# A change to a kernel

A Trainium2 kernel in raw Bass. Each change is traced through the code before it is run; then its result is given, and at the end why.

## The inputs

From the reference program:

~~~python
D_MODEL = 1024
BATCH = 1
SEQ = 512
DEPTH = 1
CHUNK = 64
EPS = 1e-6
D_RNN = 1024
RNN_BLOCKS = 8
RNN_BW = D_RNN // RNN_BLOCKS
CONV_W = 4
RG_C = 8.0
GLA_HEADS = 4
GLA_DK = 128
GLA_DV = 256
GLA_RANK = 16
GLA_TAU = 16.0
N_EXPERTS = 128
TOP_K = 8
D_EXPERT = 256
D_SHARED = 256
ROUTED_SCALE = 2.5
MOE_BLOCK = 64
IN_SPLITS = (D_RNN, D_RNN, GLA_HEADS * GLA_DK, GLA_HEADS * GLA_DK, GLA_HEADS * GLA_DV, GLA_HEADS * GLA_DV, GLA_RANK, D_MODEL, D_MODEL)
N_IN = 2 * D_RNN + 2 * GLA_HEADS * GLA_DK + 2 * GLA_HEADS * GLA_DV + GLA_RANK + 2 * D_MODEL
kernel_name = 'hybrid_rglru_gla_moe_adaln_encoder'
_drawn_inputs = setup_inputs
def setup_inputs(seed: int = 0) -> dict:
    key = jax.random.key(seed)
    ks = jax.random.split(key, 32)
    L, D = DEPTH, D_MODEL
    def nrm(k, shape, scale):
        return jax.random.normal(k, shape, jnp.float32) * scale
    def gain(k, shape):
        return 1.0 + 0.02 * jax.random.normal(k, shape, jnp.float32)
    a_pow = jax.random.uniform(ks[12], (L, D_RNN), jnp.float32, minval=0.9, maxval=0.999)
    a0 = a_pow ** (1.0 / RG_C)
    rg_lambda = jnp.log(a0) - jnp.log1p(-a0)
    return {
        'x': nrm(ks[0], (BATCH, SEQ, D), 1.0),
        'c': nrm(ks[1], (BATCH, D), 1.0),
        'ada_w': nrm(ks[2], (L, D, 6 * D), 0.5 * D ** -0.5),
        'ada_b': nrm(ks[3], (L, 6 * D), 0.02),
        'norm1_g': gain(ks[4], (L, D)),
        'w_in': nrm(ks[5], (L, D, N_IN), D ** -0.5),
        'conv_w': nrm(ks[6], (L, CONV_W, D_RNN), CONV_W ** -0.5),
        'conv_b': nrm(ks[7], (L, D_RNN), 0.02),
        'rg_wa': nrm(ks[8], (L, RNN_BLOCKS, RNN_BW, RNN_BW), RNN_BW ** -0.5),
        'rg_ba': nrm(ks[9], (L, D_RNN), 0.02),
        'rg_wx': nrm(ks[10], (L, RNN_BLOCKS, RNN_BW, RNN_BW), RNN_BW ** -0.5),
        'rg_bx': nrm(ks[11], (L, D_RNN), 0.02),
        'rg_lambda': rg_lambda,
        'gla_w_up': nrm(ks[13], (L, GLA_RANK, GLA_HEADS * GLA_DK), GLA_RANK ** -0.5),
        'gla_b_up': nrm(ks[14], (L, GLA_HEADS * GLA_DK), 0.02),
        'gla_norm_g': gain(ks[15], (L, GLA_HEADS, GLA_DV)),
        'w_branch_a': nrm(ks[16], (L, D_RNN, D), D_RNN ** -0.5),
        'w_branch_b': nrm(ks[17], (L, GLA_HEADS * GLA_DV, D), (GLA_HEADS * GLA_DV) ** -0.5),
        'w_out': nrm(ks[18], (L, D, D), D ** -0.5),
        'norm2_g': gain(ks[19], (L, D)),
        'router_w': nrm(ks[20], (L, D, N_EXPERTS), D ** -0.5),
        'router_b': nrm(ks[21], (L, N_EXPERTS), 0.01),
        'exp_w_gu': nrm(ks[22], (L, N_EXPERTS, D, 2 * D_EXPERT), D ** -0.5),
        'exp_w_down': nrm(ks[23], (L, N_EXPERTS, D_EXPERT, D), D_EXPERT ** -0.5),
        'shared_w_gu': nrm(ks[24], (L, D, 2 * D_SHARED), D ** -0.5),
        'shared_w_down': nrm(ks[25], (L, D_SHARED, D), D_SHARED ** -0.5),
        'final_g': gain(ks[26], (D,)),
    }
def setup_inputs(seed=0):
    import zlib
    import numpy as np
    out = dict(_drawn_inputs(seed))
    spreads = {}
    factors = {'norm1_g': 3.348,
     'rg_ba': 49.061,
     'rg_bx': 37.958,
     'gla_b_up': 7.915,
     'gla_norm_g': 22.325,
     'final_g': 7.63,
     'conv_b': 4.903,
     'norm2_g': 6.638,
     'router_b': 4.176}
    for name, (base, spread) in spreads.items():
        noise = np.random.default_rng([zlib.crc32(name.encode()), seed]).standard_normal(out[name].shape)
        drawn = base * np.exp(spread * noise) if base else spread * noise
        out[name] = __import__('jax').numpy.asarray(drawn.astype(out[name].dtype))
    for name, factor in factors.items():
        out[name] = (out[name] * factor).astype(out[name].dtype)
    return out
~~~

## The kernel

This version passes the check below. Parts that the changes do not touch are left out, as marked.

~~~python
from contextlib import ExitStack
import concourse.bass as bass
from concourse import mybir
ALU = mybir.AluOpType
ACT = mybir.ActivationFunctionType
F32 = mybir.dt.float32
F32R = mybir.dt.float32r
BF16 = mybir.dt.bfloat16
U32 = mybir.dt.uint32
AX_X = mybir.AxisListType.X
P = 128
T = 512
TT = T // P
D = 1024
KT = D // P
NC = 512
CHUNK = 64
NCHUNK = T // CHUNK
HEADS = 4
DK = 128
DV = 256
# ... lines 22 to 24 left out
RG_C = 8.0
EPS = 1e-6
# ... lines 27 to 40 stand in the diff
W_RX, W_RG, W_Q, W_K, W_V, W_OG, W_LR, W_GA, W_GB = 0, 1024, 2048, 2560, 3072, 4096, 5120, 5136, 6160
ADA_AFTER = {("yb", 0): (4, 5), ("ga", 0): (6,), ("ya", 0): (7,), ("ga", 1): (8, 9), ("out", 0): (10, 11)}
PIECES = 4
PK = KT // PIECES
# ... lines 45 to 86 left out
def layer_program(nc, x, c, ada_w, ada_b, norm1_g, w_in, conv_w, conv_b, rg_wa, rg_ba, rg_wx, rg_bx,
# ... lines 88 to 90 left out
    J = {name: n for n, (name, _) in enumerate(jobs)}
    emptied_by = [engine for _, engine in jobs]
    emptied_n = [emptied_by[:n + 1].count(emptied_by[n]) for n in range(len(jobs))]
    with ExitStack() as ctx:
        def sb(name, shape, dt=F32, where=ctx):
            return where.enter_context(nc.sbuf_tensor(name, shape, dt))
        def sem(name):
            return ctx.enter_context(nc.semaphore(name))
        psum = ctx.enter_context(nc.psum_tensor("psum", [P, BANKS, NC], F32))
        u2_dram = nc.dram_tensor("u2_rows", (T, D), F32, kind="Internal").ap()
        slot_dram = nc.dram_tensor("expert_rows", (TT * TILE_SLOTS + 2, D), F32, kind="Internal").ap()
# ... lines 102 to 106 left out
        iota_row = sb("iota_row", [P, P])
        block_start = sb("block_start", [P, TABLE])
# ... lines 109 to 111 left out
        rstd = sb("rstd", [P, 8])
        mods = sb("mods", [P, 8, NC])
# ... lines 114 to 124 stand in the diff
        scale_w = sb("scale_w", [P, 2, KT, NC], F32, scale_place)
        scale_place.close()
        w_hi = sb("w_hi", [P, SPLITS, PK, NC], F32R, mix)
        w_lo = sb("w_lo", [P, SPLITS, PK, NC], F32R, mix)
# ... lines 129 to 163 left out
        later = sb("later", [P, P], F32, mix)
        in_chunk = sb("in_chunk", [P, 2], F32, mix)
        state = tmp_tok[:, :, :].rearrange("p s (h v) -> p s h v", h=HEADS)
# ... lines 167 to 192 stand in the diff
        sel = sb("sel", [P, TT, E], F32, moe)
        slot = sb("slot", [P, TT, E], F32, moe)
        mask = sb("mask", [P, TT, E], F32, moe)
# ... lines 196 to 215 stand in the diff
        xg_more = router[:].rearrange("p k e -> p (k e)"), mods[:, 0:2].rearrange("p a n -> p (a n)")
# ... lines 217 to 227 stand in the diff
        dve_emptied = sem("dve_emptied")
        act_own = sem("act_own")
# ... lines 230 to 273 left out
        u2_out = [sem(f"u2_out{s}") for s in range(2)]
        fg_in = sem("fg_in")
# ... lines 276 to 284 left out
        rel_ready = sem("rel_ready")
        pick_ready = sem("pick_ready")
        idx_psum = sem("idx_psum")
        idx_ready = sem("idx_ready")
# ... lines 289 to 301 stand in the diff
        hT_ready = sem("hT_ready")
        y_psum = sem("y_psum")
# ... lines 304 to 310 stand in the diff
        w_ready = sem("w_ready")
# ... lines 312 to 314 left out
        slots_in = [[sem(f"slots_in{t}_{g}") for g in range(SUM_GROUPS)] for t in range(TT)]
# ... lines 316 to 318 left out
        def bank(name):
            return psum[:, J[name] % BANKS, :]
        def wait_job(eng, name):
            eng.wait_ge(job_done, J[name] + 1)
        def wait_emptied(eng, name):
            n = J[name]
            eng.wait_ge(act_emptied if emptied_by[n] == "act" else dve_emptied, emptied_n[n])
# ... lines 326 to 331 left out
            def settle(self):
                self.eng.wait_ge(self.s, self.n)
# ... lines 334 to 359 left out
        def split_hi(act, name, pieces=range(PIECES)):
# ... lines 361 to 370 left out
        def split_lo(dve, name, pieces=range(PIECES)):
            for p in pieces:
                at = place_of(name, p)
                dve.wait_ge(hi_ready, PIECES * S[name] + p + 1)
                dve.tensor_tensor(w_lo[:, at], raw(p), w_hi[:, at].bitcast(F32), ALU.subtract).then_inc(pieces_done, 1)
        expert_gu = exp_w_gu[0].rearrange("e (p k) f -> e p k f", k=KT)
        expert_dn = exp_w_down[0].rearrange("e (p j) n -> e p j n", j=2)
        slot_rows = [slot_dram[t * TILE_SLOTS:t * TILE_SLOTS + P * TOP_K].rearrange("(p r) d -> p r d", r=TOP_K) for t in range(TT)]
# ... lines 379 to 387 stand in the diff
        IDX = J["table"] % BANKS
        X0, GU, HT, Y0 = [(IDX + n) % BANKS for n in BANK_STEPS]
        moe_bank = lambda n: psum[:, n, :]
        def live_blocks(eng, ask=True):
            live_n = eng.value_load(live_count[0:1, 0:1], min_val=1, max_val=MOE_BLOCKS)
            with eng.Fori(0, SPANS) as span:
                with eng.If(live_n > span * (SPAN * UNROLL)):
                    with eng.Fori(0, SPAN) as group:
                        i = span * SPAN + group
                        for s in range(UNROLL):
                            b = i * UNROLL + s
                            if not ask:
                                yield i, s, b
                                continue
                            with eng.If(live_n > b):
                                yield i, s, b
                    eng.nop()
        block = ctx.enter_context(nc.Block())
        @block.sync
        def _(sp):
# ... lines 408 to 422 left out
            for n, (name, src) in enumerate(chunks):
                for p in range(PIECES):
                    if n:
                        sp.wait_ge(pieces_done, PIECES * (n - 1) + p + 1)
                    else:
# ... lines 428 to 474 stand in the diff
                if t == 3:
# ... lines 476 to 483 left out
        def _(pool):
            count = Own(pool, pool_own)
            def own(ins):
                count(ins)
                count.settle()
# ... lines 489 to 500 left out
            own(pool.affine_select(ident[:], ident[:], [[-1, P]], ALU.not_equal, 1.0, base=0, channel_multiplier=1))
            own(pool.affine_select(later[:], later[:], [[-1, P]], ALU.is_gt, 0.0, base=0, channel_multiplier=1))
            own(pool.affine_select(tri[:], tri[:], [[1, P]], ALU.is_gt, 0.0, base=0, channel_multiplier=-1))
            own(pool.memset(in_chunk[0:CHUNK, 0:1], 1.0))
            own(pool.memset(in_chunk[CHUNK:P, 1:2], 1.0))
            own(pool.iota(iota_row[:], [[1, P]], base=1, channel_multiplier=0, allow_small_or_imprecise_dtypes=True))
            own(pool.iota(block_start[:], [[P, TABLE]], base=0, channel_multiplier=0, allow_small_or_imprecise_dtypes=True))
            own(pool.memset(later[CHUNK:P, 0:CHUNK], 0.0))
            pool.nop().then_inc(consts_ready, 1)
            pool.wait_ge(row_sum, 3)
            pool.memset(wlr_lo.bitcast(F32), 0.0).then_inc(lr_zero, 1)
            wait_job(pool, ("out", 1, TT - 1))
            pool.memset(xg[:], 0.0).then_inc(xg_zero, 1)
            own(pool.iota(tok_cols[:, :, 0:1], [[0, TT], [0, 1]], base=0, channel_multiplier=1, allow_small_or_imprecise_dtypes=True))
            own(pool.iota(tok_cols[:, :, 1:2], [[P, TT], [0, 1]], base=-NO_ROW, channel_multiplier=0, allow_small_or_imprecise_dtypes=True))
            pool.nop().then_inc(xg_zero, 1)
# ... lines 517 to 535 left out
            def step(n):
                if not isinstance(n, int) or n > 0:
                    pool.wait_ge(step_done, n)
                pool.tensor_tensor(step_word[:], ones[0:1, 0:1], ones[0:1, 0:1], ALU.mult).then_inc(step_done, 1)
            def gather(n, s, at):
                pool.wait_ge(idx_ready, n + 1)
                step(at)
                pool.indirect_dma_start(rows_of(s), None, u2_dram, bass.IndirectOffsetOnAxis(row_idx[:, s], 0),
                                        bounds_check=T - 1, oob_is_err=False).then_inc(gathered[s], 16)
# ... lines 545 to 553 stand in the diff
                pool.indirect_dma_start(slot_dram, bass.IndirectOffsetOnAxis(add_idx[:, s % 2], 0), y_rows[:, s % 2], None,
                                        bounds_check=TT * TILE_SLOTS - 1, oob_is_err=False).then_inc(scattered[s % 2], 16)
        @block.scalar
        def _(act):
# ... lines 558 to 757 left out
            keep_turned(2)
# ... lines 759 to 814 stand in the diff
                act.activation(y_rows[:, s % 2], psum[:, Y0:Y0 + 2, :].rearrange("p g n -> p (g n)"), ACT.Copy, scale=row_w[:, s % 2:s % 2 + 1]).then_inc(y_ready, 1)
            for t in range(TT):
                act.wait_ge(h2_res, t + 1)
                act.activation(tmp_tok[:, 0], x_tok[:, t], ACT.Square, accum_out=stat[:, t:t + 1]).then_inc(sums3, 1)
                act.wait_ge(sums3, t + 1)
                act.activation(rstd[:, t:t + 1], stat[:, t:t + 1], ACT.Sqrt, bias=eps[:], scale=1.0 / D).then_inc(roots3, 1)
        @block.vector
        def _(dve):
# ... lines 823 to 1114 left out
            def shared_up(j):
                wait_job(dve, ("sgu", 2 * j + 1))
                wait_emptied(dve, ("sgu", 2 * j))
                tt(shT[:, j], sgate[:, j], bank(("sgu", 2 * j + 1)), ALU.mult).then_inc(dve_emptied, 1)
# ... lines 1119 to 1124 left out
            own.settle()
            ts(w_sum[:], w_sum[:], ROUTED_SCALE, None, ALU.mult).then_inc(w_part, 1)
# ... lines 1127 to 1135 stand in the diff
            dve.tensor_copy(slot[:].rearrange("p t e -> p (t e)"), bank("pos")).then_inc(dve_emptied, 1)
# ... lines 1137 to 1242 stand in the diff
                stt(row_w[:, s % 2:s % 2 + 1], got[:, s, 2:3], got[:, s, 3:4], got[:, s, 4:5], ALU.add, ALU.add).then_inc(w_ready, 1)
                dve.wait_ge(scattered[s % 2], (2 * i + s // 2) * 16 + 16)
                stt(add_idx[:, s % 2], row_idx[:, s], float(TOP_K), got[:, s, 5:6], ALU.mult, ALU.add).then_inc(add_ready, 1)
# ... lines 1246 to 1256 stand in the diff
                own.settle()
                stt(x_tok[:, t], x_tok[:, t], rstd[:, t:t + 1], row_a[:], ALU.mult, ALU.mult).then_inc(out_ready, 1)
            dve.wait_ge(fg_in, 16)
            for t in range(TT):
                rows = slots_of(t)
# ... lines 1262 to 1279 left out
        def _(pe):
# ... lines 1281 to 1439 left out
            def shared_product(t, ks):
                at = (t // 2 + 2 * (t % 2)) * P
                if ks[0] == 0:
# ... lines 1443 to 1450 stand in the diff
                wait_emptied(pe, ("u2T", t, 1))
                for k in range(KT):
                    mm = pe.matmul(bank("router")[:, t * E:(t + 1) * E], u2T[:, k, t * P:(t + 1) * P], router[:, k], start=(k == 0), stop=(k == KT - 1))
# ... lines 1454 to 1471 left out
            for t in range(TT):
                for i in range(t + 1):
                    mm = pe.matmul(bank("pos")[:, t * E:(t + 1) * E], tri[:] if i == t else ones_b[:], mask_b[:, i], start=(i == 0), stop=(i == t))
# ... lines 1475 to 1478 left out
            product("bstart_row", lambda k: nb_rep[:], lambda k: tri[:], dst=bank("bstart_row")[:, 0:E], tiles=1)
            shared_product(0, range(6, KT - 1))
            pe.wait_ge(over_ready, 1)
            product("table", lambda k: ones_b[:, 0:1], lambda k: over[:], dst=bank("table")[0:1, 0:TABLE], tiles=1)
# ... lines 1483 to 1493 stand in the diff
                if not isinstance(n, int) or n:
                    pe.wait_ge(xT_ready, n)
# ... lines 1496 to 1513 stand in the diff
            shared_product(2, range(3))
            find(1)
# ... lines 1516 to 1519 left out
            wait_emptied(pe, "bstart_row")
            turn_rows(0, 0, 16)
            shared_product(3, range(7))
# ... lines 1523 to 1549 stand in the diff
            pe.wait_ge(xT_ready, live_n + 2)
            pe.wait_ge(idx_ready, live_n + AHEAD)
            pe.wait_ge(h_ready, live_n + 1)
            pe.wait_ge(dve_emptied, emptied_by.count("dve"))
# ... lines 1554 to 1572 left out
def kernel(**inputs):
# ... lines 1574 to 1579 left out
    for name in _INS:
        a = _np.ascontiguousarray(inputs[name])
        arrays[f"in_{name}"] = a
        args.append(nc.dram_tensor(f"in_{name}", a.shape, _mybir.dt.from_np(a.dtype), kind="ExternalInput").ap())
# ... lines 1584 to 1587 left out
~~~

## The check

Each version is built for the chip and then run in the instruction-level simulator with its race detector on. The run must end, and the outputs must be finite and agree with the reference within bounds. A version can fail by a data race, a semaphore race, a deadlock, NaN or inf, wrong values, a read of memory that it has not written, or a refusal by the build. The simulator fills memory that was never written with NaN and refuses most reads of bytes that still belong to an earlier tile.

## Change 1, to the kernel above

~~~diff
--- before.py
+++ after.py
@@ -27,14 +27,19 @@
 E = 128
 TOP_K = 8
 DE = 256
-MOE_BLOCKS = (T * TOP_K - E) // P + E
+STREAMS = 2
+W = P // STREAMS
+PARTS = (T * TOP_K - E) // W + E
+MOE_BLOCKS = -(-PARTS // STREAMS)
 UNROLL, SPAN = 4, 4
 SPANS = -(-MOE_BLOCKS // (UNROLL * SPAN))
 AHEAD = 4
+STEPS = SPANS * SPAN * UNROLL + 2 * UNROLL
+STAGES = 3
 BANK_STEPS = 5, 7, 1, 2
 TILE_SLOTS = P * TOP_K + TOP_K
 NO_ROW = 2 * T
-TABLE = SPANS * SPAN * UNROLL + 2 * UNROLL
+TABLE = STREAMS * STEPS
 SUM_GROUPS = 4
 ROUTED_SCALE = 2.5
 BANKS = 8
@@ -114,11 +119,8 @@
         g2_row = mods[:, 6:8, :].rearrange("p a b -> p (a b)")
         row_a = sb("row_a", [P, D])
         tmp_tok = sb("tmp_tok", [P, 2, D])
-        ring_place = ExitStack()
-        ring = sb("ring", [P, 2, KT, NC], F32, ring_place)
-        ring_place.close()
-        gu_hi = sb("gu_hi", [P, 2, KT, 2 * DE], F32R)
         mix = ExitStack()
+        ring = sb("ring", [P, 2, KT, NC], F32, mix)
         uT_hi = sb("uT_hi", [P, KT, T], F32R, mix)
         uT_lo = sb("uT_lo", [P, KT, T], F32R, mix)
         scale_place = ExitStack()
@@ -167,26 +169,23 @@
         CW, CB, BA, BX, LAM, GN, AB, N1, CC = 0, 32, 40, 48, 56, 64, 72, 88, 96
         mix.close()
         moe = ExitStack()
-        lo_place = ExitStack()
-        slots_b = sb("slots_b", [P, TOP_K, D], F32, lo_place)
-        lo_place.close()
-        gu_lo = sb("gu_lo", [P, 2, KT, 2 * DE], F32R, moe)
-        raw_second = slots_b[:, TOP_K // 2:].rearrange("p k (a n) -> p (k a) n", a=2)
-        raw_place = ExitStack()
-        slots_c = sb("slots_c", [P, TOP_K, D], F32, raw_place)
-        raw_place.close()
-        gu_raw = sb("gu_raw", [P, KT, 2 * DE], F32, moe)
-        w_dn = sb("w_dn", [P, 3, 2, D], F32, moe)
+        slots_place = ExitStack()
+        slots = sb("slots", [P, 3, TOP_K, D], F32, slots_place)
+        slots_place.close()
+        stage = sb("stage", [P, STAGES, 6, D], F32, moe)
+        w_now = sb("w_now", [P, STREAMS, 6, D], F32, moe)
+        gu_part = lambda q, k: w_now[:, q, k // 2, (k % 2) * NC:(k % 2 + 1) * NC]
+        dn_part = lambda q, j, g: w_now[:, q, 4 + j, g * NC:(g + 1) * NC]
         u2T = ring[:, 1]
-        sgu_w = w_dn[:, 1:3].rearrange("p o j (a n) -> p (o j a) n", a=2)
-        xT_hi = sb("xT_hi", [P, 2, KT, P], F32R, moe)
-        xT_lo = sb("xT_lo", [P, 2, KT, P], F32R, moe)
+        sgu_w = ring[:, 0]
+        xT = sb("xT", [P, 2, KT, P], F32, moe)
+        square = xT[:, 0].rearrange("p k n -> p (k n)")
+        w_left = xT[:, 1, 0:TT]
         xg = sb("xg", [P, 2, D], F32, moe)
+        sdown_w = xg
         y_rows = tmp_tok
-        w_left = slots_b[:, TOP_K // 2, 0:TT * E].rearrange("p (t e) -> p t e", t=TT)
-        shT = sb("shT", [P, 2, T], F32, moe)
-        sdown_w = sb("sdown_w", [P, 2, D], F32, moe)
-        square = sdown_w[:, 0]
+        shT = mods[:, 4:6]
+        rows = sb("rows", [P, D], F32, moe)
         router = sb("router", [P, KT, E], F32, moe)
         bias_row = sb("bias_row", [P, E], F32, moe)
         scores = sb("scores", [P, TT, E], F32, moe)
@@ -196,20 +195,19 @@
         mask_b = sb("mask_b", [P, TT, E], BF16, moe)
         top8 = sb("top8", [P, TT, TOP_K], F32, moe)
         w3 = sb("w3", [P, 4, TT, E], BF16, moe)
-        n_col = sb("n_col", [P, 8], F32, moe)
+        n_col = sb("n_col", [P, 16], F32, moe)
         nb_rep = sb("nb_rep", [P, P], BF16, moe)
         over = sb("over", [P, TABLE], BF16, moe)
-        expert_of = mods[0:1, 2, 0:TABLE].bitcast(U32)
-        live_of = mods[0:1, 3, 0:TABLE].bitcast(U32)
+        step_expert = mods[0:1, 2, 0:TABLE].bitcast(U32)
+        step_load = mods[0:1, 2, 256:256 + TABLE].bitcast(U32)
+        step_loads = mods[0:1, 3, 0:TABLE].bitcast(U32)
         pick = scores[:, 0:2].bitcast(BF16).rearrange("p a (b n) -> p (a b) n", b=2)
-        pick_cols = sb("pick_cols", [P, TT, 6], BF16, moe)
+        pick_cols = sb("pick_cols", [P, TT, STREAMS, 6], BF16, moe)
         tok_cols = sb("tok_cols", [P, TT, 2], F32, moe)
         w_sum = sb("w_sum", [P, TT], F32, moe)
         got = sb("got", [P, UNROLL, 8], F32, moe)
-        rel = sb("rel", [P, TT, 1], F32, moe)
+        rel = sb("rel", [P, TT, STREAMS], F32, moe)
         row_idx = sb("row_idx", [P, UNROLL, 1], U32, moe)
-        order_of = mods[0:1, 4, 0:TABLE].bitcast(U32)
-        fresh_of = mods[0:1, 5, 0:TABLE].bitcast(U32)
         add_idx = sb("add_idx", [P, 2, 1], U32, moe)
         live_count = sb("live_count", [1, 1], U32, moe)
         row_w = sb("row_w", [P, 2], F32, moe)
@@ -217,11 +215,12 @@
         gate_h = sel[:, 0:2].rearrange("p a n -> p (a n)")
         h_tok = sel[:, 2:4].rearrange("p a n -> p (a n)")
         hT = mask[:, 0:2]
-        live_row = square[0:1, 0:TABLE]
-        expert_row = square[0:1, 256:512]
-        fresh_row = square[0:1, 512:768]
-        sgate = sdown_w[:, 1].rearrange("p (j n) -> p j n", j=2)
-        slots_a = ring[:].rearrange("p r (s a) n -> p (r s) (a n)", a=2)
+        live_row = rows[0:1, 0:TABLE]
+        expert_row = rows[0:1, 256:256 + TABLE]
+        fresh_row = rows[0:1, 512:512 + TABLE]
+        turn_row = rows[0:1, 768:768 + TABLE]
+        by_step = lambda row, q: row[:, 0:TABLE].rearrange("o (n q) -> o q n", q=STREAMS)[:, q]
+        sgate = tmp_tok[:, 0].rearrange("p (j n) -> p j n", j=2)
         moe.close()
         job_done = sem("job_done")
         act_emptied = sem("act_emptied")
@@ -289,13 +288,13 @@
         gathered = [sem(f"gathered{s}") for s in range(UNROLL)]
         xT_psum = sem("xT_psum")
         xT_ready = sem("xT_ready")
-        xT_hi_ready = sem("xT_hi_ready")
-        gu_in = [sem(f"gu_in{p}") for p in range(PIECES)]
-        second_in = [sem(f"second_in{p}") for p in range(PIECES)]
-        gu_hi_ready = sem("gu_hi_ready")
-        gu_split = sem("gu_split")
-        w_loaded = [sem(f"w_loaded{s}") for s in range(UNROLL)]
-        gu_done = sem("gu_done")
+        first_gu = [[sem(f"first_gu{q}_{g}") for g in range(2)] for q in range(STREAMS)]
+        first_dn = [sem(f"first_dn{q}") for q in range(STREAMS)]
+        gu_in = [sem(f"gu_in{g}") for g in range(2)]
+        dn_in = sem("dn_in")
+        gu_moved = [sem(f"gu_moved{g}") for g in range(2)]
+        dn_moved = sem("dn_moved")
+        gu_used = sem("gu_used")
         silu_done = sem("silu_done")
         h_ready = sem("h_ready")
         hT_psum = sem("hT_psum")
@@ -304,7 +303,6 @@
         y_ready = sem("y_ready")
         scattered = [sem(f"scattered{s}") for s in range(2)]
         found = sem("found")
-        sgu_used = sem("sgu_used")
         w_part = sem("w_part")
         w_done = sem("w_done")
         first_ready = sem("first_ready")
@@ -379,9 +377,9 @@
         def rows_of(s):
             return (xg[:, 0], xg[:, 1], *xg_more)[s % UNROLL]
         def slots_of(t):
-            return (slots_a, slots_b, slots_c)[t % 3]
-        def gu_of(w, order, p):
-            return w[:, bass.ds(order % 2, 1), PK * p:PK * p + PK].rearrange("p o k f -> p (o k) f")
+            return slots[:, t % 3]
+        def staged(load, first, n):
+            return stage[:, bass.ds((load + 1) % STAGES, 1), first:first + n].rearrange("p o a n -> p (o a) n")
         x_rows = x[0].rearrange("(t p) d -> p t d", p=P)
         SMALL = 1 + 2 * TT
         VECS = 9
@@ -428,47 +426,50 @@
                         sp.wait_ge(row_sum, 1)
                     sp.dma_start(raw(p), src[:, PK * p:PK * p + PK]).then_inc(piece_in[p], 16)
             sp.wait_ge(pieces_done, PIECES * len(chunks))
-            wait_job(sp, ("out", 1, TT - 1))
             sp.dma_start(sgu_w, k_major(shared_w_gu[0])).then_inc(shared_in[0], 16)
             wait_emptied(sp, ("out", 1, TT - 1))
-            def load_piece(e, p, to=gu_raw, landed=gu_in):
-                sp.dma_start(to[:, PK * p:PK * p + PK], expert_gu[bass.ds(e, 1), :, PK * p:PK * p + PK].rearrange("o p k f -> p (o k) f")).then_inc(landed[p], 16)
+            def gu_half(e, g):
+                return expert_gu[bass.ds(e, 1), :, 4 * g:4 * g + 4].rearrange("o p k f -> p (o k f)")
+            def dn_whole(e):
+                return expert_dn[bass.ds(e, 1)].rearrange("o p j n -> p (o j n)")
             sp.wait_ge(first_ready, 1)
-            first = sp.value_load(expert_of[0:1, 0:1], min_val=0, max_val=E - 1)
-            for p in range(PIECES):
-                load_piece(first, p)
-            sp.dma_start(w_dn[:, 0], expert_dn[bass.ds(first, 1)].rearrange("o p j n -> p (o j) n")).then_inc(w_loaded[0], 16)
+            experts = []
+            for q in range(STREAMS):
+                if q == 1:
+                    sp.wait_ge(first_ready, 2)
+                experts.append(sp.value_load(step_expert[0:1, q:q + 1], min_val=0, max_val=E - 1))
+                for g in range(2):
+                    sp.dma_start(w_now[:, q, 2 * g:2 * g + 2].rearrange("p a n -> p (a n)"), gu_half(experts[q], g)).then_inc(first_gu[q][g], 16)
+            for q in range(STREAMS):
+                sp.dma_start(w_now[:, q, 4:6].rearrange("p a n -> p (a n)"), dn_whole(experts[q])).then_inc(first_dn[q], 16)
+            for g in range(2):
+                sp.nop().then_inc(gu_in[g], 16)
+            sp.nop().then_inc(dn_in, 16)
             sp.wait_ge(tables_ready, 1)
-            def load_gu(b):
-                fresh = sp.value_load(fresh_of[0:1, bass.ds(b, 1)], min_val=0, max_val=1)
-                with sp.If(fresh > 0):
-                    e = sp.value_load(expert_of[0:1, bass.ds(b, 1)], min_val=0, max_val=E - 1)
-                    order = sp.value_load(order_of[0:1, bass.ds(b, 1)], min_val=0, max_val=E)
-                    for p in range(PIECES):
-                        sp.wait_ge(gu_split, order * PIECES + p + 1)
-                        load_piece(e, p)
-            def load_down(b, s):
-                with sp.If(live_n > b):
-                    e = sp.value_load(expert_of[0:1, bass.ds(b, 1)], min_val=0, max_val=E - 1)
-                    fresh = sp.value_load(fresh_of[0:1, bass.ds(b, 1)], min_val=0, max_val=1)
-                    order = sp.value_load(order_of[0:1, bass.ds(b, 1)], min_val=0, max_val=E)
-                    sp.wait_ge(y_psum, b + 1)
-                    sp.dma_start(w_dn[:, bass.ds(order % 3, 1)].rearrange("p o j n -> p (o j) n"), expert_dn[bass.ds(e, 1)].rearrange("o p j n -> p (o j) n"),
-                                 cond=fresh > 0, bounds_check="skip_entire_dma").then_inc(w_loaded[s], 16)
-            fresh = sp.value_load(fresh_of[0:1, 1:2], min_val=0, max_val=1)
-            with sp.If(fresh > 0):
-                second = sp.value_load(expert_of[0:1, 1:2], min_val=0, max_val=E - 1)
-                for p in range(PIECES):
-                    load_piece(second, p, raw_second, second_in)
+            def load(n, q):
+                turn = sp.value_load(step_load[0:1, bass.ds(STREAMS * n + q, 1)], min_val=0, max_val=TABLE)
+                with sp.If(turn > 0):
+                    e = sp.value_load(step_expert[0:1, bass.ds(STREAMS * n + q, 1)], min_val=0, max_val=E - 1)
+                    for g in range(2):
+                        sp.wait_ge(gu_in[g], turn * 16)
+                        sp.wait_ge(gu_moved[g], turn)
+                        sp.dma_start(staged(turn, 2 * g, 2).rearrange("p a n -> p (a n)"), gu_half(e, g)).then_inc(gu_in[g], 16)
+                    sp.wait_ge(dn_in, turn * 16)
+                    sp.wait_ge(dn_moved, turn)
+                    sp.dma_start(staged(turn, 4, 2).rearrange("p a n -> p (a n)"), dn_whole(e)).then_inc(dn_in, 16)
+            load(1, 0)
+            wait_job(sp, ("sgu", TT - 1))
+            for q in range(1, STREAMS):
+                load(1, q)
+            for i, s, b in live_blocks(sp, ask=False):
+                for q in range(STREAMS):
+                    load(b + 2, q)
             live_n = sp.value_load(live_count[0:1, 0:1], min_val=1, max_val=MOE_BLOCKS)
-            load_gu(2)
-            wait_job(sp, ("sgu", TT - 1))
-            load_down(1, 1)
-            for i, s, b in live_blocks(sp, ask=False):
-                load_gu(b + 3)
-                load_down(b + 2, (s + 2) % UNROLL)
+            sp.wait_ge(xT_psum, live_n + 2)
+            for s in range(UNROLL):
+                sp.wait_ge(gathered[s], (live_n + AHEAD - 1 - s) // UNROLL * 16 + 16)
+            sp.dma_start(row_a[:], final_g.rearrange("(o d) -> o d", o=1).broadcast_to([P, D])).then_inc(fg_in, 16)
             sp.dma_start(sdown_w[:], shared_w_down[0].rearrange("(j p) n -> p j n", p=P)).then_inc(shared_in[1], 16)
-            live_n = sp.value_load(live_count[0:1, 0:1], min_val=1, max_val=MOE_BLOCKS)
             sp.wait_ge(scattered[0], (live_n + 1) // 2 * 16 + 16)
             sp.wait_ge(scattered[1], live_n // 2 * 16 + 16)
             for t in range(TT):
@@ -545,9 +546,17 @@
             for n in range(AHEAD):
                 gather(n, n, n)
             pool.wait_ge(tables_ready, 1)
+            def move_down(n):
+                pool.wait_ge(y_psum, n + 3)
+                for q in range(STREAMS):
+                    turn = pool.value_load(step_load[0:1, bass.ds(STREAMS * n + q, 1)], min_val=0, max_val=TABLE)
+                    with pool.If(turn > 0):
+                        pool.wait_ge(dn_in, turn * 16 + 16)
+                        pool.tensor_copy(w_now[:, q, 4:6], staged(turn, 4, 2)).then_inc(dn_moved, 1)
             for i, s, b in live_blocks(pool):
                 pool.wait_ge(xT_psum, b + 1)
                 gather(b + AHEAD, s, 2 * b + AHEAD)
+                move_down(b + 1)
                 pool.wait_ge(y_ready, b + 3)
                 pool.wait_ge(add_ready, b + 1)
                 step(2 * b + AHEAD + 1)
@@ -759,56 +768,39 @@
             keep_turned(3)
             wait_job(act, "router")
             act.activation(scores[:].rearrange("p t e -> p (t e)"), bank("router"), ACT.Sigmoid).then_inc(act_emptied, 1)
-            act.dma_start(row_a[:], final_g.rearrange("(o d) -> o d", o=1).broadcast_to([P, D])).then_inc(fg_in, 16)
             def shared_gate(j):
                 wait_job(act, ("sgu", 2 * j))
                 act.activation(sgate[:, j], bank(("sgu", 2 * j)), ACT.Silu).then_inc(act_emptied, 1)
+            act.wait_ge(u2_out[0], 32)
             shared_gate(0)
-            def rows_hi(n, s):
+            def rows_turned(n, s):
                 act.wait_ge(xT_psum, n + 1)
-                act.activation(xT_hi[:, s % 2].rearrange("p k n -> p (k n)"), psum[:, X0:X0 + 2, :].rearrange("p g n -> p (g n)"), ACT.Copy).then_inc(xT_hi_ready, 1)
-            def first_hi(pieces):
-                for p in pieces:
-                    act.wait_ge(gu_in[p], 16)
-                    act.activation(gu_hi[:, 0, PK * p:PK * p + PK], gu_raw[:, PK * p:PK * p + PK], ACT.Copy).then_inc(gu_hi_ready, 1)
-            def second_hi():
-                fresh = act.value_load(fresh_of[0:1, 1:2], min_val=0, max_val=1)
-                with act.If(fresh > 0):
-                    for p in range(PIECES):
-                        if p < PIECES - 1:
-                            act.wait_ge(sgu_used, p + 1)
-                        else:
-                            wait_job(act, ("sgu", TT - 1))
-                        act.wait_ge(second_in[p], 16)
-                        act.nop().then_inc(gu_in[p], 16)
-                        act.activation(gu_hi[:, 1, PK * p:PK * p + PK], raw_second[:, PK * p:PK * p + PK], ACT.Copy).then_inc(gu_hi_ready, 1)
-            def expert_hi(n, pieces):
-                fresh = act.value_load(fresh_of[0:1, bass.ds(n, 1)], min_val=0, max_val=1)
-                with act.If(fresh > 0):
-                    order = act.value_load(order_of[0:1, bass.ds(n, 1)], min_val=0, max_val=E)
-                    for p in pieces:
-                        act.wait_ge(gu_in[p], order * 16 + 16)
-                        act.activation(gu_of(gu_hi, order, p), gu_raw[:, PK * p:PK * p + PK], ACT.Copy).then_inc(gu_hi_ready, 1)
+                act.activation(xT[:, s % 2].rearrange("p k n -> p (k n)"), psum[:, X0:X0 + 2, :].rearrange("p g n -> p (g n)"), ACT.Copy).then_inc(xT_ready, 1)
+            def move_second(n):
+                act.wait_ge(gu_used, 2 * n)
+                for q in range(STREAMS):
+                    turn = act.value_load(step_load[0:1, bass.ds(STREAMS * n + q, 1)], min_val=0, max_val=TABLE)
+                    with act.If(turn > 0):
+                        act.wait_ge(gu_in[1], turn * 16 + 16)
+                        act.activation(w_now[:, q, 2:4], staged(turn, 2, 2), ACT.Copy).then_inc(gu_moved[1], 1)
             def silu(n):
-                act.wait_ge(gu_done, n + 1)
+                act.wait_ge(gu_used, 2 * n + 2)
                 if not isinstance(n, int) or n:
                     act.wait_ge(h_ready, n)
                 act.activation(gate_h, moe_bank(GU)[:, 0:DE], ACT.Silu).then_inc(silu_done, 1)
             act.nop().then_inc(y_ready, 2)
-            first_hi(range(PIECES))
-            rows_hi(0, 0)
+            rows_turned(0, 0)
             shared_gate(1)
+            rows_turned(1, 1)
             act.wait_ge(tables_ready, 1)
-            second_hi()
-            rows_hi(1, 1)
             silu(0)
+            move_second(1)
             for i, s, b in live_blocks(act):
-                rows_hi(b + 2, s)
+                rows_turned(b + 2, s)
                 act.wait_ge(hT_psum, b + 1)
                 act.activation(hT.rearrange("p j n -> p (j n)"), moe_bank(HT)[:, 0:2 * P], ACT.Copy).then_inc(hT_ready, 1)
-                expert_hi(b + 2, range(PIECES - 1))
                 silu(b + 1)
-                expert_hi(b + 2, (PIECES - 1,))
+                move_second(b + 2)
                 act.wait_ge(w_ready, b + 1)
                 act.wait_ge(scattered[s % 2], (2 * i + s // 2) * 16 + 16)
                 act.wait_ge(y_psum, b + 4)
@@ -1127,9 +1119,9 @@
             wait_job(dve, "count")
             dve.tensor_copy(n_col[:, 0:1], bank("count")[:, 0:1]).then_inc(dve_emptied, 1)
             wait_emptied(dve, "count")
-            own(ts(n_col[:, 4:8], block_start[:, 0:TT], n_col[:, 0:1], None, ALU.is_lt))
-            own.settle()
-            own(dve.tensor_reduce(n_col[:, 1:2], n_col[:, 4:8], AX_X, ALU.add))
+            own(ts(n_col[:, 8:16], block_start[:, 0:T // W], n_col[:, 0:1], None, ALU.is_lt))
+            own.settle()
+            own(dve.tensor_reduce(n_col[:, 1:2], n_col[:, 8:16], AX_X, ALU.add))
             own.settle()
             ts(nb_rep[:], ones_b[:], n_col[:, 1:2], None, ALU.mult).then_inc(nb_ready, 1)
             wait_job(dve, "pos")
@@ -1137,106 +1129,97 @@
             wait_job(dve, "bstart_col")
             tt(n_col[:, 3:4], bank("bstart_col")[:, 0:1], n_col[:, 1:2], ALU.add).then_inc(dve_emptied, 1)
             wait_emptied(dve, "bstart_col")
-            own(ts(n_col[:, 3:4], n_col[:, 3:4], float(P), None, ALU.mult))
+            own(ts(n_col[:, 3:4], n_col[:, 3:4], float(W), None, ALU.mult))
             own.settle()
             wait_job(dve, "bstart_row")
-            ts(sel[:, 0], bank("bstart_row")[:, 0:E], float(P), 1.0, ALU.mult, ALU.add).then_inc(dve_emptied, 1)
+            ts(sel[:, 0], bank("bstart_row")[:, 0:E], float(W), 1.0, ALU.mult, ALU.add).then_inc(dve_emptied, 1)
             wait_emptied(dve, "bstart_row")
             ts(over[:], block_start[:], n_col[:, 3:4], None, ALU.is_ge).then_inc(over_ready, 1)
             own(dve.tensor_tensor_scan(w3[:, 3].rearrange("p t e -> p (t e)"), mask_b[:].rearrange("p t e -> p (t e)"),
                                        mask_b[:].rearrange("p t e -> p (t e)"), -1.0, ALU.add, ALU.bypass))
             wait_job(dve, "table")
-            own(ts(expert_row[:, 0:TABLE], bank("table")[0:1, 0:TABLE], float(E - 1), None, ALU.min))
-            own.settle()
-            own(dve.tensor_copy(expert_of, expert_row[:, 0:TABLE]))
+            own(ts(expert_row, bank("table")[0:1, 0:TABLE], float(E - 1), None, ALU.min))
+            ts(live_row, bank("table")[0:1, 0:TABLE], float(E), None, ALU.is_lt).then_inc(dve_emptied, 1)
+            own.settle()
+            wait_emptied(dve, "table")
+            own(dve.tensor_copy(by_step(step_expert, 0), expert_row[:, 0:STEPS]))
+            own(dve.tensor_reduce(n_col[0:1, 2:3], live_row.rearrange("o (n q) -> o q n", q=STREAMS)[:, 0], AX_X, ALU.add))
             own.settle()
             dve.nop().then_inc(first_ready, 1)
-            dve.nop().then_inc(gu_split, PIECES)
+            own(dve.tensor_copy(live_count[:], n_col[0:1, 2:3]))
+            own.settle()
+            steps = dve.value_load(live_count[0:1, 0:1], min_val=1, max_val=MOE_BLOCKS)
+            own(dve.tensor_copy(by_step(step_expert, 1), expert_row[:, bass.ds(steps, STEPS)]))
+            own.settle()
+            dve.nop().then_inc(first_ready, 1)
             own(tt(slot[:], slot[:], sel[:, 0:1].broadcast_to([P, TT, E]), ALU.add))
             own.settle()
             own(tt(slot[:], slot[:], mask_b[:], ALU.mult))
             dve.wait_ge(xg_zero, 2)
-            own(dve.tensor_copy(pick_cols[:, :, 0:2], tok_cols[:]))
+            for q in range(STREAMS):
+                own(dve.tensor_copy(pick_cols[:, :, q, 0:2], tok_cols[:]))
             dve.wait_ge(w_done, 1)
             own.settle()
             def pick_rows(n):
-                e = dve.value_load(expert_of[0:1, bass.ds(n, 1)], min_val=0, max_val=E - 1)
+                chosen = [dve.value_load(step_expert[0:1, bass.ds(STREAMS * n + q, 1)], min_val=0, max_val=E - 1) for q in range(STREAMS)]
                 if not isinstance(n, int) or n:
                     dve.wait_ge(idx_psum, n)
-                ts(rel[:], slot[:, :, bass.ds(e, 1)], block_start[:, bass.ds(n, 1)], None, ALU.subtract).then_inc(rel_ready, 1)
-                dve.tensor_copy(pick_cols[:, :, 2:6], w3[:, :, :, bass.ds(e, 1)].rearrange("p w t o -> p t (w o)")).then_inc(pick_ready, 1)
-                dve.wait_ge(rel_ready, n + 1)
-                tt(pick, iota_row[:].unsqueeze(1).broadcast_to([P, TT, P]), rel[:].broadcast_to([P, TT, P]), ALU.is_equal).then_inc(pick_ready, 1)
+                for q in range(STREAMS):
+                    ts(rel[:, :, q:q + 1], slot[:, :, bass.ds(chosen[q], 1)], block_start[:, bass.ds(steps * q + n, 1)], None, ALU.subtract).then_inc(rel_ready, 1)
+                for q in range(STREAMS):
+                    dve.tensor_copy(pick_cols[:, :, q, 2:6], w3[:, :, :, bass.ds(chosen[q], 1)].rearrange("p w t o -> p t (w o)")).then_inc(pick_ready, 1)
+                dve.wait_ge(rel_ready, STREAMS * n + STREAMS)
+                tt(pick.rearrange("p t (q w) -> p t q w", q=STREAMS), iota_row[:, 0:W].unsqueeze(1).unsqueeze(1).broadcast_to([P, TT, STREAMS, W]),
+                   rel[:].unsqueeze(3).broadcast_to([P, TT, STREAMS, W]), ALU.is_equal).then_inc(pick_ready, 1)
             def find_rows(n, s):
                 dve.wait_ge(idx_psum, n + 1)
                 dve.tensor_copy(got[:, s, 0:6], moe_bank(IDX)[:, 0:6]).then_inc(found, 1)
                 dve.wait_ge(found, n + 1)
                 stt(row_idx[:, s], got[:, s, 0:1], float(NO_ROW), got[:, s, 1:2], ALU.add, ALU.add).then_inc(idx_ready, 1)
-            def rows_lo(n, s):
-                dve.wait_ge(xT_hi_ready, n + 1)
-                tt(xT_lo[:, s % 2].rearrange("p k n -> p (k n)"), psum[:, X0:X0 + 2, :].rearrange("p g n -> p (g n)"),
-                   xT_hi[:, s % 2].rearrange("p k n -> p (k n)").bitcast(F32), ALU.subtract).then_inc(xT_ready, 1)
-            def first_lo(pieces):
-                for p in pieces:
-                    dve.wait_ge(gu_hi_ready, p + 1)
-                    at = slice(PK * p, PK * p + PK)
-                    tt(gu_lo[:, 0, at], gu_raw[:, at], gu_hi[:, 0, at].bitcast(F32), ALU.subtract).then_inc(gu_split, 1)
-            def second_lo(pieces):
-                fresh = dve.value_load(fresh_of[0:1, 1:2], min_val=0, max_val=1)
-                with dve.If(fresh > 0):
-                    for p in pieces:
-                        dve.wait_ge(gu_hi_ready, PIECES + p + 1)
-                        at = slice(PK * p, PK * p + PK)
-                        tt(gu_lo[:, 1, at], raw_second[:, at], gu_hi[:, 1, at].bitcast(F32), ALU.subtract).then_inc(gu_split, 1)
-            def expert_lo(n, pieces):
-                fresh = dve.value_load(fresh_of[0:1, bass.ds(n, 1)], min_val=0, max_val=1)
-                with dve.If(fresh > 0):
-                    order = dve.value_load(order_of[0:1, bass.ds(n, 1)], min_val=0, max_val=E)
-                    for p in pieces:
-                        dve.wait_ge(gu_hi_ready, order * PIECES + p + 1)
-                        tt(gu_of(gu_lo, order, p), gu_raw[:, PK * p:PK * p + PK], gu_of(gu_hi, order, p).bitcast(F32), ALU.subtract).then_inc(gu_split, 1)
+            def move_first(n):
+                dve.wait_ge(gu_used, 2 * n - 1)
+                for q in range(STREAMS):
+                    turn = dve.value_load(step_load[0:1, bass.ds(STREAMS * n + q, 1)], min_val=0, max_val=TABLE)
+                    with dve.If(turn > 0):
+                        dve.wait_ge(gu_in[0], turn * 16 + 16)
+                        dve.tensor_copy(w_now[:, q, 0:2], staged(turn, 0, 2)).then_inc(gu_moved[0], 1)
             def gated_up(n):
                 dve.wait_ge(silu_done, n + 1)
                 if not isinstance(n, int) or n:
                     dve.wait_ge(hT_psum, n)
                 tt(h_tok, gate_h, moe_bank(GU)[:, DE:2 * DE], ALU.mult).then_inc(h_ready, 1)
             def tables():
-                own(ts(live_row, bank("table")[0:1, 0:TABLE], float(E), None, ALU.is_lt))
-                ts(live_of[0:1, :], bank("table")[0:1, 0:TABLE], float(E), None, ALU.is_lt).then_inc(dve_emptied, 1)
+                own(ts(n_col[0:1, 3:4], n_col[0:1, 2:3], float(W), None, ALU.mult))
+                own(tt(fresh_row[:, 1:TABLE], expert_row[:, 1:TABLE], expert_row[:, 0:TABLE - 1], ALU.not_equal))
+                own(dve.memset(fresh_row[:, 0:1], 0.0))
                 own.settle()
-                own(dve.tensor_reduce(n_col[0:1, 2:3], live_row, AX_X, ALU.add))
-                own(dve.memset(fresh_row[:, 0:1], 1.0))
-                own(tt(fresh_row[:, 1:TABLE], expert_row[:, 1:TABLE], expert_row[:, 0:TABLE - 1], ALU.not_equal))
+                own(tt(fresh_row, fresh_row, live_row, ALU.mult))
                 own.settle()
-                own(dve.tensor_copy(live_count[:], n_col[0:1, 2:3]))
-                own(tt(fresh_row[:, 0:TABLE], fresh_row[:, 0:TABLE], live_row, ALU.mult))
+                for q in range(STREAMS):
+                    own(stt(by_step(turn_row, q), block_start[0:1, 0:STEPS], n_col[0:1, 3:4], fresh_row[:, bass.ds(steps * q, STEPS)], ALU.is_lt, ALU.mult))
                 own.settle()
-                own(dve.tensor_copy(fresh_of, fresh_row[:, 0:TABLE]))
-                own(dve.tensor_tensor_scan(live_row, fresh_row[:, 0:TABLE], fresh_row[:, 0:TABLE], -1.0, ALU.add, ALU.bypass))
+                own(dve.memset(turn_row[:, 0:STREAMS], 0.0))
                 own.settle()
-                own(dve.tensor_copy(order_of, live_row))
+                own(dve.tensor_tensor_scan(live_row, turn_row, turn_row, 0.0, ALU.add, ALU.bypass))
                 own.settle()
-                wait_emptied(dve, "table")
+                own(dve.tensor_copy(step_loads, live_row))
+                own(tt(step_load, live_row, turn_row, ALU.mult))
+                own.settle()
                 dve.nop().then_inc(tables_ready, 1)
             pick_rows(0)
             find_rows(0, 0)
+            pick_rows(1)
             tables()
-            pick_rows(1)
             find_rows(1, 1)
             pick_rows(2)
-            first_lo(range(2))
             shared_up(0)
             find_rows(2, 2)
-            first_lo(range(2, PIECES))
-            rows_lo(0, 0)
             pick_rows(3)
-            second_lo(range(2))
             find_rows(3, 3)
-            rows_lo(1, 1)
-            second_lo(range(2, PIECES))
             pick_rows(AHEAD)
+            shared_up(1)
             gated_up(0)
-            shared_up(1)
+            move_first(1)
             for i, s, b in live_blocks(dve):
                 dve.wait_ge(idx_ready, b + 1)
                 dve.wait_ge(y_ready, b + 1)
@@ -1246,11 +1229,9 @@
                 dve.wait_ge(w_ready, b + 1)
                 dve.wait_ge(add_ready, b + 1)
                 find_rows(b + AHEAD, s)
-                rows_lo(b + 2, s)
                 pick_rows(b + AHEAD + 1)
-                expert_lo(b + 2, range(PIECES - 1))
                 gated_up(b + 1)
-                expert_lo(b + 2, (PIECES - 1,))
+                move_first(b + 2)
             def normed(t):
                 dve.wait_ge(roots3, t + 1)
                 own(dve.reciprocal(rstd[:, t:t + 1], rstd[:, t:t + 1]))
@@ -1443,8 +1424,6 @@
                     start_job(("sgu", t))
                 for k in ks:
                     mm = pe.matmul(bank(("sgu", t)), sgu_w[:, k, at:at + P], u2T[:, k], start=(k == 0), stop=(k == KT - 1))
-                    if t == TT - 1 and k % PK == PK - 1 and k < KT - 1:
-                        mm.then_inc(sgu_used, 1)
                 if ks[-1] == KT - 1:
                     end_job(mm)
             def route(t):
@@ -1483,11 +1462,13 @@
             shared_product(0, range(KT - 1, KT))
             shared_product(1, range(6))
             def find(n):
-                pe.wait_ge(pick_ready, 2 * n + 2)
+                pe.wait_ge(pick_ready, (STREAMS + 1) * (n + 1))
                 if not isinstance(n, int) or n:
                     pe.wait_ge(idx_ready, n)
                 for t in range(TT):
-                    mm = pe.matmul(moe_bank(IDX)[:, 0:6], pick[:, t], pick_cols[:, t], start=(t == 0), stop=(t == TT - 1))
+                    for q in range(STREAMS):
+                        at = slice(q * W, q * W + W)
+                        mm = pe.matmul(moe_bank(IDX)[at, 0:6], pick[:, t, at], pick_cols[:, t, q], start=(t == 0), stop=(t == TT - 1))
                 mm.then_inc(idx_psum, 1)
             def turn_rows(n, s, uses):
                 pe.wait_ge(gathered[s], uses)
@@ -1496,18 +1477,19 @@
                 for k in range(KT):
                     mm = pe.transpose(moe_bank(X0 + k // 4)[:, (k % 4) * P:(k % 4 + 1) * P], rows_of(s)[:, bass.ds(k, P, KT)], ident[:])
                 mm.then_inc(xT_psum, 1)
-            def gate_up(n, s, order):
-                pe.wait_ge(xT_hi_ready, n + 1)
-                pe.wait_ge(gu_hi_ready, order * PIECES + PIECES)
-                for m, (w, rows) in enumerate(((gu_hi, xT_hi), (gu_hi, xT_lo), (gu_lo, xT_hi))):
-                    if m == 1:
-                        pe.wait_ge(xT_ready, n + 1)
-                    elif m == 2:
-                        pe.wait_ge(gu_split, order * PIECES + 2 * PIECES)
-                    for k in range(KT):
-                        mm = pe.matmul(moe_bank(GU), rows[:, s % 2, k], w[:, bass.ds(order % 2, 1), k].rearrange("p o n -> p (o n)"),
-                                       start=(k == 0 and m == 0), stop=(k == KT - 1 and m == 2))
-                mm.then_inc(gu_done, 1)
+            def gate_up(n, s, loads):
+                pe.wait_ge(xT_ready, n + 1)
+                for g in range(2):
+                    if loads is None:
+                        for q in range(STREAMS):
+                            pe.wait_ge(first_gu[q][g], 16)
+                    else:
+                        pe.wait_ge(gu_moved[g], loads + STAGES)
+                    for k in range(4 * g, 4 * g + 4):
+                        for q in range(STREAMS):
+                            at = slice(q * W, q * W + W)
+                            mm = pe.matmul(moe_bank(GU)[at, :], xT[:, s % 2, k, at], gu_part(q, k), start=(k == 0), stop=(k == KT - 1))
+                    mm.then_inc(gu_used, 1)
             pe.nop().then_inc(y_psum, 3)
             find(0)
             shared_product(1, range(6, KT))
@@ -1523,27 +1505,33 @@
             turn_rows(1, 1, 16)
             shared_product(3, range(7, KT))
             find(3)
-            gate_up(0, 0, 0)
+            for g in range(2):
+                pe.nop().then_inc(gu_moved[g], STAGES)
+            pe.nop().then_inc(dn_moved, STAGES)
+            gate_up(0, 0, None)
             wait_emptied(pe, ("sgu", 1))
             wait_emptied(pe, ("sgu", 2))
             pe.wait_ge(tables_ready, 1)
+            for q in range(STREAMS):
+                pe.wait_ge(first_dn[q], 16)
             for i, s, b in live_blocks(pe):
-                order = pe.value_load(order_of[0:1, bass.ds(b, 1)], min_val=0, max_val=E)
-                after = pe.value_load(order_of[0:1, bass.ds(b + 1, 1)], min_val=0, max_val=E)
+                loads = pe.value_load(step_loads[0:1, bass.ds(STREAMS * b + STREAMS - 1, 1)], min_val=0, max_val=TABLE)
+                after = pe.value_load(step_loads[0:1, bass.ds(STREAMS * b + 2 * STREAMS - 1, 1)], min_val=0, max_val=TABLE)
                 turn_rows(b + 2, (s + 2) % UNROLL, 16 * (i + (s + 2) // UNROLL) + 16)
-                find(b + AHEAD)
                 pe.wait_ge(h_ready, b + 1)
                 for j in range(2):
                     mm = pe.transpose(moe_bank(HT)[:, j * P:(j + 1) * P], h_tok[:, bass.ds(j, P, 2)], ident[:])
                 mm.then_inc(hT_psum, 1)
+                find(b + AHEAD)
                 gate_up(b + 1, s + 1, after)
                 pe.wait_ge(hT_ready, b + 1)
-                pe.wait_ge(w_loaded[s], 16 * i + 16)
+                pe.wait_ge(dn_moved, loads + STAGES)
                 pe.wait_ge(y_ready, b + 2)
                 for g in range(2):
                     for j in range(2):
-                        mm = pe.matmul(moe_bank(Y0 + g), hT[:, j], w_dn[:, bass.ds(order % 3, 1), j, g * NC:(g + 1) * NC].rearrange("p o n -> p (o n)"),
-                                       start=(j == 0), stop=(j == 1))
+                        for q in range(STREAMS):
+                            at = slice(q * W, q * W + W)
+                            mm = pe.matmul(moe_bank(Y0 + g)[at, :], hT[:, j, at], dn_part(q, j, g), start=(j == 0), stop=(j == 1))
                 mm.then_inc(y_psum, 1)
             live_n = pe.value_load(live_count[0:1, 0:1], min_val=1, max_val=MOE_BLOCKS)
             pe.wait_ge(y_ready, live_n + 2)
~~~

### Trace

1. The diff in order.
 - Constants: `W` = 64, `PARTS` = 3968//64 + 128 = 190, `MOE_BLOCKS` = 95, `SPANS` = 6, `STEPS` = 96 + 8 = 104, `TABLE` = 208.
 - Tiles: `ring` moves into `mix`. `stage`, `w_now`, `slots`, `xT` and `rows` are new, and `shT`, `sgate`, `sdown_w` and `square` become aliases.
 - Small tiles: `n_col` has 16 columns. `pick_cols` and `rel` gain a stream axis. `step_expert`, `step_load` and `step_loads` lie in `mods`.
 - Semaphores: `first_gu`, `first_dn`, `gu_in`, `dn_in`, `gu_moved`, `dn_moved` and `gu_used` are new.
 - SP: loads of whole experts into a three-slot stage, and `final_g` and `sdown_w` loaded late.
 - Pool: `move_down`. ACT: `rows_turned`, `move_second`. DVE: block counting, tables, `pick_rows`, `move_first`.
 - PE: two 64-row halves per matmul in the `IDX`, `GU` and `Y0` banks.

2. Can the stage ring deadlock or be overwritten early? PE puts 3 on `gu_moved[g]` and `dn_moved`. Load `turn` waits for `gu_moved[g]` >= `turn`, so turn 1 passes on the initial 3, and turn 4 needs turn 1 moved. Turn 4 goes to slot 5 % 3 = 2, the slot of turn 1 (2 % 3 = 2). Turns 2 and 3 take slots 0 and 1. Each slot is reused only after its move.

3. Does a fully loading schedule progress? Step 1 has turns 1 and 2, and step 2 has turns 3 and 4. `move_first(1)` waits for `gu_used` >= 1 and `move_second(1)` for 2; both come from `gate_up(0)`. PE's `gate_up(1)` then sees 2 + 3 = 5. Pool's `move_down(1)` waits for `y_psum` >= 4, which is 3 plus step 0. PE's step 0 down product needs `dn_moved` >= 3 and `y_ready` >= 2, both initial. Turn 4's down load needs `dn_moved` >= 4, and that move needs none of step 2's loads. A middle trip b = 5 has the same form: `move_second(7)` waits for 14, which `gate_up(6)` gives. No cycle appears.

4. Does `stage` overwrite `ring`? Both start where `mix` started. `ring` covers 0 to 32 KiB. Stage slots are 24 KiB, so slot 2 covers 48 to 72 KiB. Only `load(1, 0)`, at most turn 1 into slot 2, precedes `wait_job(sp, ("sgu", TT - 1))`. Slots 0 and 1 are filled after it, so the live `u2T` and `sgu_w` are kept.

5. Are the half-array matmuls legal? `xT[:, s % 2, k, at]` is a stationary operand of 64 columns, and the output starts at partition 0 or 64. The Trainium skill's PSUM page says that a first matmul clears bits only in the quadrants written, so stream 1 with `start` at k = 0 leaves partitions 0-63 alone. Both streams are column tiles over the same rows, which may share a bank. This closes.

6. Is `xg` free for `sdown_w`? Gathers number live_n + 4. For live_n = 5, semaphore 0 gets gathers 0, 4 and 8, and the wait is (5 + 3)//4·16 + 16 = 48. SP also waits for `xT_psum` live_n + 2, the number of turns. This closes.

7. What does the block arithmetic assume? The new lines are `ts(n_col[:, 8:16], block_start[:, 0:T // W], n_col[:, 0:1], None, ALU.is_lt)`, `ts(n_col[:, 3:4], n_col[:, 3:4], float(W), ...)`, and `block_start[0:1, 0:STEPS] < n_col[0:1, 3:4]` with that column equal to steps·64. All want `block_start[n]` = 64n.

8. Who writes `block_start`? The printed Pool line is `own(pool.iota(block_start[:], [[P, TABLE]], base=0, ...))`, and no hunk touches it. `P` stays 128, so entry n is 128n. The only width that follows the change is `TABLE`.

9. Run with 32 assignments per expert, the mean (4096/128). The entries 0, 128, ... give one block below 32, so every expert has one block. Expert e's slots start at 64e + 1, and its end `n_col[:, 3]` is 64(e + 1). `over[e, n]` is 128n >= 64(e + 1), so the `table` count at n is 2n: 0, 2, 4, ... Experts 1, 3, 5 never appear. Table entry 63 names expert 126 and entry 64 is dead, so about 64 entries are live and `live_count` is about 32.

10. Does `pick_rows` still find the skipped expert's rows? It selects one expert's column and subtracts `block_start`. For n = 1 it chooses expert 2, whose slots begin at 129, and subtracts 128, giving 1 to 32, which match `iota_row[:, 0:W]`. Expert 1's slots, 65 to 96, are picked at no step. Real counts are uneven, but a step of 128 across starts packed at 64 still omits about half of the blocks. An expert with over 64 rows also loses its rows 65 to 128.

11. Loads go wrong as well. With steps = 32 the live test is 128n < 2048, so turns exist only for n < 16. Later steps keep old experts in `w_now`. The counts remain consistent in `step_load` and `step_loads`, so waits are still met.

12. What becomes of the omitted assignments? Each scatter writes `slot_dram` row `row_idx * TOP_K` plus a rank-dependent offset. The row of an omitted pair gets no scatter. The final sum reads `slot_rows[t]`, all P·TOP_K rows of each tile, for each token. In the printed code the only writer of `slot_dram` is the Pool scatter. Its preparatory lines are partly left out, so whether anything fills it beforehand cannot be seen. Without such a fill these rows hold the simulator's NaN. With a fill the result would be finite and wrong.

13. Weighing. The pipeline counters, stage lifetimes and half-bank matmuls close on the printed lines. The stale iota pitch is certain on every schedule and drops many token-expert products. No printed wait makes it hang. The expected first symptom is NaN from slot rows that no scatter filled, with finite wrong values next if those rows are initialised in the omitted code, and a reported unwritten read behind that.

Verdict before the run: it produces NaN or inf (chance of passing: 4 in 100).

### Result

The version produced NaN or inf.

~~~text
NonfiniteError: expert_rows has 171008 nan elements, 65.234375%
~~~

## Trying a fix

Steps 8 to 12 found this. In `expert_rows`, the name of `slot_dram`, 171008 elements at 65.234375% make 167 of 256 rows of `D` = 1024: rows that no scatter filled. `block_start` must advance by `W`, so its iota is repaired; its readers already assume that pitch.

~~~diff
--- before.py
+++ after.py
@@ -506,5 +506,5 @@
             own(pool.memset(in_chunk[CHUNK:P, 1:2], 1.0))
             own(pool.iota(iota_row[:], [[1, P]], base=1, channel_multiplier=0, allow_small_or_imprecise_dtypes=True))
-            own(pool.iota(block_start[:], [[P, TABLE]], base=0, channel_multiplier=0, allow_small_or_imprecise_dtypes=True))
+            own(pool.iota(block_start[:], [[W, TABLE]], base=0, channel_multiplier=0, allow_small_or_imprecise_dtypes=True))
             own(pool.memset(later[CHUNK:P, 0:CHUNK], 0.0))
             pool.nop().then_inc(consts_ready, 1)
~~~

With entry n at 64n, block counts, the `over` table, `rel` and the `fresh_row` limit agree, so every routed pair lies in one picked block and is scattered. The largest entry is 207·64 = 13248, exact in F32, and no tile grows. More steps now run than before, up to 95, and the final sums of finite rows come into play, so a lifetime fault in an alias could still show. The printed waits close, which favours a pass. Chance of passing: 83 in 100.

The patched version passed the check.

The run confirms the repair in the simulator; the patched version was not run on a chip. The patch cures the fault at its source, adds no order and gives up no part of the change. The longer loop that the forecast feared met no fault. That the printed waits close does not settle the left-out lines, and the run covers only the counts of its own inputs.

## Why change 1 failed

The rule comes from the code: entry n of `block_start` must equal n times the block width, because the ends in `n_col[:, 3:4]`, the starts in `sel[:, 0]` and the match against `iota_row[:, 0:W]` are all counted in that width. Before the change the scale was `float(P)` and the match range was `P` wide, which agreed with the iota. On a chip the sum would take whatever those DRAM rows held, and the omitted expert products would be missing.

The trace in hindsight. The verdict was right. Steps 7 to 9 decided it by comparing the 64-row arithmetic with the unchanged pitch of 128. Step 10 overreaches in "An expert with over 64 rows also loses its rows 65 to 128". That holds for 65 to 128 rows, which get one block. An expert with 129 or more rows gets at least two, and from a start at an odd multiple of 64 the block at start + 64 picks rows 65 to 128, while rows 1 to 64 are lost. Step 1 is also wrong in two details that do not bear on the fault: `gu_in` existed before the change, with one semaphore per piece, and `sgate` and `square` were already aliases, of the old `sdown_w`.

Step 12 left open whether left-out lines fill `slot_dram`. The NaN in `expert_rows` shows that many of the rows read had no fill. The even load in step 9 was an assumption; the real counts are not printed. The passing run of the patched version met no fault in the places closed by steps 2 to 6.

To carry over. When a change narrows a block width, list every constant built from the old width, including generated index tables in hunks that the diff does not touch, and evaluate the table's first entries against the new starts and match range.
